# Expert phase, groups of one full tile and one few-row tile (MIXED): how the Activation queue advances the counts `x_hi` and `a_hi` for the tile it does not round

A Trainium2 kernel in raw Bass, reviewed for correctness before it was run.

## The reference

~~~python
import math
import jax, jax.numpy as jnp
from jax import lax
import numpy as np
D_MODEL = 2048
BATCH = 1
SEQ = 1024
DEPTH = 1
DEC_BATCH = 8
DEC_SEQ = 16
PAST_LEN = 512
CHUNK = 64
Q_BLOCK = 128
EPS = 1e-6
D_CONV = D_MODEL // 2
CONV_WIDTH = 3
D_ATTN = D_MODEL - D_CONV
N_HEADS = 8
HEAD_DIM = D_ATTN // (2 * N_HEADS)
V_DIM = 2 * HEAD_DIM
D_PROJ = 3 * D_CONV + 3 * D_ATTN
SPLITS = (D_CONV, 2 * D_CONV, 3 * D_CONV, 3 * D_CONV + D_ATTN, 3 * D_CONV + 2 * D_ATTN)
N_GROUPS = 4
EXPERTS_PER_GROUP = 8
N_EXPERTS = N_GROUPS * EXPERTS_PER_GROUP
TOP_K = 2
D_EXPERT = 512
kernel_name = "hymba_conv_diffattn_hiermoe_stream_step"
def rms_norm(x, g):
    xf = x.astype(jnp.float32)
    y = xf * lax.rsqrt(jnp.mean(xf * xf, axis=-1, keepdims=True) + EPS)
    return (y * g.astype(jnp.float32)).astype(x.dtype)
def diff_lambda(lq1, lk1, lq2, lk2, lam_init):
    f = jnp.float32
    return (jnp.exp(jnp.sum(lq1.astype(f) * lk1.astype(f)))
            - jnp.exp(jnp.sum(lq2.astype(f) * lk2.astype(f))) + lam_init)
def diff_attend(q, k, v, mask, lam):
    s = jnp.einsum('bqhmd,bkhmd->bmhqk', q, k).astype(jnp.float32) * (HEAD_DIM ** -0.5)
    if mask is not None:
        s = jnp.where(mask, s, -jnp.inf)
    p = jax.nn.softmax(s, axis=-1)
    a = p[:, 0] - lam * p[:, 1]
    return jnp.einsum('bhqk,bkhe->bqhe', a.astype(v.dtype), v)
def prompt_diff_attention(q, k, v, lam):
    B, T = q.shape[:2]
    nb = T // Q_BLOCK
    qb = q.reshape(B, nb, Q_BLOCK, N_HEADS, 2, HEAD_DIM).transpose(1, 0, 2, 3, 4, 5)
    k_chunk = jnp.arange(T) // CHUNK
    def one(args):
        i, qi = args
        q_chunk = (i * Q_BLOCK + jnp.arange(Q_BLOCK)) // CHUNK
        mask = k_chunk[None, :] <= q_chunk[:, None]
        return diff_attend(qi, k, v, mask, lam)
    o = lax.map(one, (jnp.arange(nb), qb))
    return o.transpose(1, 0, 2, 3, 4).reshape(B, T, N_HEADS, V_DIM)
def short_conv(b_gate, c_gate, x_in, prev, conv_w):
    u = c_gate * x_in
    u_ext = jnp.concatenate([prev, u], axis=1)
    T = u.shape[1]
    y = sum(conv_w[j] * u_ext[:, j:j + T] for j in range(CONV_WIDTH))
    return b_gate * y, u_ext[:, -(CONV_WIDTH - 1):]
def mixer_sublayer(x, conv_prev, k_past, v_past, norm_g, w_in, conv_w, lam, lam_init, head_norm, w_out):
    B, T = x.shape[:2]
    z = rms_norm(x, norm_g) @ w_in
    b_gate, c_gate, x_in, q, k, v = jnp.split(z, SPLITS, axis=-1)
    q = q.reshape(B, T, N_HEADS, 2, HEAD_DIM)
    k = k.reshape(B, T, N_HEADS, 2, HEAD_DIM)
    v = v.reshape(B, T, N_HEADS, V_DIM)
    a, conv_state = short_conv(b_gate, c_gate, x_in, conv_prev, conv_w)
    if k_past is None:
        o = prompt_diff_attention(q, k, v, lam)
    else:
        o = diff_attend(q, jnp.concatenate([k_past, k], axis=1),
                        jnp.concatenate([v_past, v], axis=1), None, lam)
    o = (rms_norm(o, head_norm) * (1.0 - lam_init)).reshape(B, T, D_ATTN)
    y = jnp.concatenate([a, o], axis=-1) @ w_out
    return x + y, k, v, conv_state
def hier_moe(h, w_rg, b_rg, w_re, b_re, w_ei, w_eo):
    B, T, D = h.shape
    n = B * T
    f32 = jnp.float32
    hf = h.reshape(n, D)
    lg = (hf @ w_rg).astype(f32) + b_rg.astype(f32)
    pg = jax.nn.softmax(lg, axis=-1)
    g = jnp.argmax(lg, axis=-1)
    gate_g = jnp.take_along_axis(pg, g[:, None], axis=-1)
    le = ((hf @ w_re).astype(f32) + b_re.astype(f32)).reshape(n, N_GROUPS, EXPERTS_PER_GROUP)
    le_g = jnp.take_along_axis(le, g[:, None, None], axis=1)[:, 0]
    top_v, top_i = lax.top_k(le_g, TOP_K)
    w_tok = gate_g * jax.nn.softmax(top_v, axis=-1)
    eid = (g[:, None] * EXPERTS_PER_GROUP + top_i).reshape(-1)
    tok = jnp.repeat(jnp.arange(n), TOP_K)
    order = jnp.argsort(eid)
    tok_s = tok[order]
    w_s = w_tok.reshape(-1)[order]
    sizes = jnp.bincount(eid, length=N_EXPERTS).astype(jnp.int32)
    xs = hf[tok_s]
    gu = lax.ragged_dot(xs, w_ei, sizes)
    gate, up = jnp.split(gu, 2, axis=-1)
    ys = lax.ragged_dot(jax.nn.silu(gate) * up, w_eo, sizes)
    y = jnp.zeros_like(hf).at[tok_s].add(ys * w_s[:, None].astype(ys.dtype))
    return y.reshape(B, T, D)
def setup_inputs(seed: int = 0) -> dict:
    key = jax.random.key(seed)
    ks = jax.random.split(key, 24)
    nrm = lambda k, s, sc: jax.random.normal(k, s, jnp.float32) * sc
    L = DEPTH
    return {
        "x_prompt": nrm(ks[0], (BATCH, SEQ, D_MODEL), 1.0),
        "x_sample": nrm(ks[1], (DEC_BATCH, DEC_SEQ, D_MODEL), 1.0),
        "cache_k": nrm(ks[2], (L, DEC_BATCH, PAST_LEN, N_HEADS, 2, HEAD_DIM), 1.0),
        "cache_v": nrm(ks[3], (L, DEC_BATCH, PAST_LEN, N_HEADS, V_DIM), 1.0),
        "state_conv": nrm(ks[4], (L, DEC_BATCH, CONV_WIDTH - 1, D_CONV), 1.0),
        "norm_mix": 1.0 + nrm(ks[5], (L, D_MODEL), 0.02),
        "w_in": nrm(ks[6], (L, D_MODEL, D_PROJ), D_MODEL ** -0.5),
        "conv_w": nrm(ks[7], (L, CONV_WIDTH, D_CONV), CONV_WIDTH ** -0.5),
        "lambda_q1": nrm(ks[8], (L, HEAD_DIM), 0.1),
        "lambda_k1": nrm(ks[9], (L, HEAD_DIM), 0.1),
        "lambda_q2": nrm(ks[10], (L, HEAD_DIM), 0.1),
        "lambda_k2": nrm(ks[11], (L, HEAD_DIM), 0.1),
        "head_norm": 1.0 + nrm(ks[12], (L, V_DIM), 0.02),
        "w_out": nrm(ks[13], (L, D_MODEL, D_MODEL), D_MODEL ** -0.5),
        "norm_ffn": 1.0 + nrm(ks[14], (L, D_MODEL), 0.02),
        "w_router_group": nrm(ks[15], (L, D_MODEL, N_GROUPS), D_MODEL ** -0.5),
        "b_router_group": nrm(ks[16], (L, N_GROUPS), 0.01),
        "w_router_expert": nrm(ks[17], (L, D_MODEL, N_EXPERTS), D_MODEL ** -0.5),
        "b_router_expert": nrm(ks[18], (L, N_EXPERTS), 0.01),
        "w_expert_in": nrm(ks[19], (L, N_EXPERTS, D_MODEL, 2 * D_EXPERT), D_MODEL ** -0.5),
        "w_expert_out": nrm(ks[20], (L, N_EXPERTS, D_EXPERT, D_MODEL), D_EXPERT ** -0.5),
        "norm_final": 1.0 + nrm(ks[21], (D_MODEL,), 0.02),
    }
def reference(x_prompt, x_sample, cache_k, cache_v, state_conv, norm_mix, w_in, conv_w,
              lambda_q1, lambda_k1, lambda_q2, lambda_k2, head_norm, w_out, norm_ffn,
              w_router_group, b_router_group, w_router_expert, b_router_expert,
              w_expert_in, w_expert_out, norm_final):
    hp, hs = x_prompt, x_sample
    kp_l, vp_l, cp_l, ks_l, vs_l, cs_l = [], [], [], [], [], []
    for l in range(DEPTH):
        lam_init = 0.8 - 0.6 * math.exp(-0.3 * l)
        lam = diff_lambda(lambda_q1[l], lambda_k1[l], lambda_q2[l], lambda_k2[l], lam_init)
        zero_conv = jnp.zeros((hp.shape[0], CONV_WIDTH - 1, D_CONV), hp.dtype)
        hp, kp, vp, cp = mixer_sublayer(hp, zero_conv, None, None, norm_mix[l], w_in[l], conv_w[l],
                                        lam, lam_init, head_norm[l], w_out[l])
        hp = hp + hier_moe(rms_norm(hp, norm_ffn[l]), w_router_group[l], b_router_group[l],
                           w_router_expert[l], b_router_expert[l], w_expert_in[l], w_expert_out[l])
        hs, ksn, vsn, csn = mixer_sublayer(hs, state_conv[l], cache_k[l], cache_v[l], norm_mix[l], w_in[l],
                                           conv_w[l], lam, lam_init, head_norm[l], w_out[l])
        hs = hs + hier_moe(rms_norm(hs, norm_ffn[l]), w_router_group[l], b_router_group[l],
                           w_router_expert[l], b_router_expert[l], w_expert_in[l], w_expert_out[l])
        kp_l.append(kp); vp_l.append(vp); cp_l.append(cp)
        ks_l.append(ksn); vs_l.append(vsn); cs_l.append(csn)
    y_prompt = rms_norm(hp, norm_final)
    y_sample = rms_norm(hs, norm_final)
    k_prompt = jnp.stack(kp_l)
    v_prompt = jnp.stack(vp_l)
    conv_prompt = jnp.stack(cp_l)
    k_sample = jnp.stack(ks_l)
    v_sample = jnp.stack(vs_l)
    conv_sample = jnp.stack(cs_l)
    return (y_prompt, y_sample, k_prompt, v_prompt, conv_prompt, k_sample, v_sample, conv_sample)
_drawn_inputs = setup_inputs
def setup_inputs(seed=0):
    import zlib
    import numpy as np
    out = dict(_drawn_inputs(seed))
    spreads = {}
    factors = {'lambda_k1': 6.625,
     'lambda_q2': 6.894,
     'head_norm': 9.5,
     'b_router_group': 15.372,
     'b_router_expert': 14.56,
     'norm_final': 7.59,
     'norm_ffn': 3.838}
    for name, (base, spread) in spreads.items():
        noise = np.random.default_rng([zlib.crc32(name.encode()), seed]).standard_normal(out[name].shape)
        drawn = base * np.exp(spread * noise) if base else spread * noise
        out[name] = __import__('jax').numpy.asarray(drawn.astype(out[name].dtype))
    for name, factor in factors.items():
        out[name] = (out[name] * factor).astype(out[name].dtype)
    return out
~~~

## The kernel before

This version failed with a semaphore race:

~~~text
SemaphoreRace: Activation (I-12178) increments semaphore 148:e_x_hi from 16 to 20 and is not ordered after DVE (I-13029)'s wait for it >= 15, which can be met by Activation (I-11882) (incremented it to 15) and also by this update: on hardware the wait may pass after either.
~~~

Parts that the change does not touch are left out, as marked.

~~~python
from contextlib import ExitStack
import numpy as np
import concourse.bass as bass
from concourse import mybir
F32 = mybir.dt.float32
F32R = mybir.dt.float32r
I32 = mybir.dt.int32
U32 = mybir.dt.uint32
ALU = mybir.AluOpType
ACT = mybir.ActivationFunctionType
AX = mybir.AxisListType
ds = bass.ds
P = 128
D = 2048
PROMPT = 1024
STREAMS = 8
NEW = 16
PAST = 512
TOK = PROMPT + STREAMS * NEW
NT = TOK // P
KT = D // P
HALF = KT // 2
NB = 3
BLK = TOK // NB
DC = D // 2
CH = DC // P
HEADS = 8
DH = 64
VD = 128
SCALE = DH ** -0.5
LAM_INIT = 0.8 - 0.6
EPS = 1e-6
MASKED = -1e30
GROUPS = 4
PER = 8
EXPERTS = GROUPS * PER
TOPK = 2
DE = 512
NR = GROUPS + EXPERTS
GROUP = 2 * P
MAXG = TOPK * TOK // GROUP + EXPERTS - 1
SLOT_GROUPS = MAXG + 3
BIG = 1e30
NO_ROW = 1 << 20
SL = 3
RAW = 6
AHEAD = 4
class Ctx:
    def __init__(self, nc, io):
        self.nc, self.io, self.in_use = nc, io, []
        self.passed = nc.alloc_semaphore("passed")
    def sem(self, name):
        self.in_use.append(self.nc.alloc_semaphore(name))
# ... lines 54 to 65 left out
def phase_turn(c, hT_hi, hT_lo, z, chunks_of_weights):
    nc, io, sem = c.nc, c.io, c.sem
    XS = 4
    with ExitStack() as mem:
        x = mem.enter_context(nc.sbuf_tensor("n_x", [P, XS, D], F32))
        ssq = mem.enter_context(nc.sbuf_tensor("n_ssq", [P, NT], F32))
        rstd = mem.enter_context(nc.sbuf_tensor("n_rstd", [P, NT], F32))
        lw = mem.enter_context(nc.sbuf_tensor("n_lw", [P, 8], F32))
# ... lines 74 to 79 left out
        PIECES = (range(0, 5), range(5, 10), range(10, KT))
        tp = mem.enter_context(nc.psum_tensor("n_tp", [P, 4, 512], F32))
# ... lines 82 to 203 left out
def weight_chunks(c, tag, w_raw, w_hi, w_lo):
# ... lines 205 to 212 left out
    def split_half(pool, n, half):
# ... lines 214 to 223 left out
        pool.tensor_tensor(w_lo[:, part, :], w_raw[:, part, :], w_hi[:, part, :], ALU.subtract).then_inc(split[half], 1)
    def products(pe, n, half, z, x_hi, x_lo, blocks=range(NB)):
        pe.wait_ge(split[half], n + 2)
        for b in blocks:
# ... lines 228 to 230 left out
            for j in range(HALF):
                k = half * HALF + j
                xk = k % x_hi.shape[1]
                out = z[:, b, 0:BLK]
                pe.matmul(out, w_hi[:, k, :], x_hi[:, xk, cols], start=(k == 0), stop=False)
                pe.matmul(out, w_hi[:, k, :], x_lo[:, xk, cols], start=False, stop=False)
                mm = pe.matmul(out, w_lo[:, k, :], x_hi[:, xk, cols], start=False, stop=(k == KT - 1))
            if half == 1:
                mm.then_inc(z_done[b], 1)
        if half == 0:
            mm.then_inc(half0_used, 1)
    def first_products(pe, b, ks, z, x_hi, x_lo):
        cols = slice(b * BLK, (b + 1) * BLK)
        out = z[:, b, 0:BLK]
        for k in ks:
            if k % HALF == 0:
                pe.wait_ge(split[k // HALF], 2)
            pe.matmul(out, w_hi[:, k, :], x_hi[:, k, cols], start=(k == 0), stop=False)
            pe.matmul(out, w_hi[:, k, :], x_lo[:, k, cols], start=False, stop=False)
            mm = pe.matmul(out, w_lo[:, k, :], x_hi[:, k, cols], start=False, stop=(k == KT - 1))
            if k == HALF - 1 and b == NB - 1:
                mm.then_inc(half0_used, 1)
# ... lines 253 to 255 left out
def phase_project(c, hT_hi, hT_lo, z, chunks_of_weights, st):
    nc, io, sem = c.nc, c.io, c.sem
    NCONV = 3 * CH
    with ExitStack() as mem:
        def sb(name, shape, dt=F32):
            return mem.enter_context(nc.sbuf_tensor(name, shape, dt))
# ... lines 262 to 269 left out
        tp = mem.enter_context(nc.psum_tensor("p_tp", [P, NB, 512], F32))
        t_ps = mem.enter_context(nc.psum_tensor("p_t", [P, 2, 512], F32))
# ... lines 272 to 278 left out
        NQ = NCONV + CH
        N = NQ + 2 * CH
        tr = slice(0, 3 * P)
        with nc.Block() as block:
# ... lines 283 to 345 left out
            def _(dve):
# ... lines 347 to 349 left out
                STEPS = 12
# ... lines 351 to 482 left out
class Streams:
    KB, VB = 3, 2
    HALF_OF_ROWS = HALF * TOK
    def __init__(self, c):
# ... lines 487 to 489 left out
        with ExitStack() as mem:
            def sb(name, shape):
                return mem.enter_context(nc.sbuf_tensor(name, shape, F32))
# ... lines 493 to 520 left out
def phase_decode(c, st, projected, q_heads, k_heads, v_heads, head_loaded):
    nc, io, sem = c.nc, c.io, c.sem
    HG = 4
    G = HEADS // HG
    KEYS = PAST + NEW
    PT = PAST // P
    W = 2 * NEW
    with ExitStack() as mem:
        def sb(name, shape, dt=F32):
            return mem.enter_context(nc.sbuf_tensor(name, shape, dt))
# ... lines 531 to 536 left out
        t_ps = mem.enter_context(nc.psum_tensor("d_t", [P, 2, 512], F32))
        s_ps = mem.enter_context(nc.psum_tensor("d_s", [P, G, 1024], F32))
        at_ps = mem.enter_context(nc.psum_tensor("d_at_ps", [P, 512], F32))
        o_ps = mem.enter_context(nc.psum_tensor("d_o_ps", [P, 512], F32))
# ... lines 541 to 709 left out
def phase_attend(c, o_hi, o_lo, q, k_rows, v, head_loaded, streams_stored, first_weights, z):
    nc, io, sem = c.nc, c.io, c.sem
    QT = PROMPT // P
    BF16 = mybir.dt.bfloat16
    ORDER = (7, 0, 6, 1, 5, 2, 4, 3)
    TILES = HEADS * QT
    PAIRS = TILES // 2
    PER_HEAD = QT // 2
    SLOTS = 3
    BIG, SMALL = 0, 1
    COLS = (HEADS + 1) * QT
    BATCHES = ((0, 3), (3, 5), (5, 6), (6, 8))
    SQUARES = {PER_HEAD * h + 5: h for h in range(HEADS - 1)}
    ROOTS = {PER_HEAD * (h1 - 1) + 6: n for n, (_, h1) in enumerate(BATCHES[:-1])}
    SCALES = {15: HEADS, 16: 0, 18: 1, 19: 2, 23: 3, 24: 4, 27: 5}
    SCALED = {h: n + 1 for n, h in enumerate(SCALES.values())}
    OUTS = ((HEADS, 0), (HEADS, 1), (0, 0), (0, 1), (1, 0), (1, 1), (2, 0), (2, 1), (3, 0), (3, 1), (4, 0), (4, 1), (5, 0), (5, 1))
    FIRST_OUT = 16
    LAST_OUTS = ((6, 0), (6, 1), (7, 0), (7, 1))
    FIRST_UNITS = 2
    ROUNDED, LEFT = {26: 0, 30: 1}, {28: 0, 31: 1}
    UNIT_HEADS = first_weights.QK * FIRST_UNITS
    OUTS_OF_UNITS = 2 + 2 * UNIT_HEADS
# ... lines 733 to 742 left out
    with ExitStack() as mem:
        def sb(name, shape, dt=F32):
            return mem.enter_context(nc.sbuf_tensor(name, shape, dt))
# ... lines 746 to 757 left out
        s_big = mem.enter_context(nc.psum_tensor("a_s_big", [P, 2, PROMPT], F32))
        s_small = mem.enter_context(nc.psum_tensor("a_s_small", [P, 2, PROMPT // 2], F32))
        t_ps = mem.enter_context(nc.psum_tensor("a_t", [P, 512], F32))
        o_ps = mem.enter_context(nc.psum_tensor("a_o_ps", [P, 512], F32))
# ... lines 762 to 1070 left out
def phase_mix_out(c, a_hi, a_lo, o_hi, o_lo, weights, z):
    nc, io, sem = c.nc, c.io, c.sem
    WC = 4 * P
    NCH = D // WC
    QK = 2
    NQ = KT // QK
    BEGUN = 2
    LOADED = 4
    AK = 2
    FIRST = (NT + 1) // 2
    PASSES = (tuple(range(FIRST)), tuple(range(FIRST, NT)))
    ROUNDS = 2 * NCH
    with ExitStack() as mem:
        def sb(name, shape, dt=F32):
            return mem.enter_context(nc.sbuf_tensor(name, shape, dt))
# ... lines 1086 to 1095 left out
        mem.enter_context(nc.psum_tensor("m_z_place", [P, FIRST, WC], F32))
        tp = mem.enter_context(nc.psum_tensor("m_tp", [P, 2, 4, P], F32))
        lg_ps = mem.enter_context(nc.psum_tensor("m_lg", [P, 512], F32))
# ... lines 1099 to 1116 left out
        def cat(k, t):
            cols = slice(t * P, (t + 1) * P)
            if k < CH:
                return o_hi[:, k, cols], o_lo[:, k, cols]
            return a_hi[:, k - CH, cols], a_lo[:, k - CH, cols]
        def rows_of(dram, v, s):
            t = tiles(v)[s]
# ... lines 1124 to 1129 left out
        with nc.Block() as block:
# ... lines 1131 to 1230 left out
            def _(act):
                for n in range(CH // AK):
                    part = slice(n * AK, (n + 1) * AK)
                    act.dma_start(a_hi[:, part, :].bitcast(F32), io.conv_hi[part, :, :].rearrange("c p n -> p c n")).then_inc(conv_loaded[n], 16)
                    act.dma_start(a_lo[:, part, :].bitcast(F32), io.conv_lo[part, :, :].rearrange("c p n -> p c n")).then_inc(conv_loaded[n], 16)
                for v in range(ROUNDS):
# ... lines 1237 to 1259 left out
UIN, UOUT = KT // 2, D // 512
BLOCK_OF = (0, 2, 1, 3)
FEW = P // 2
SMALL, FULL, MIXED, PAIR = 1, 2, 3, 4
FIELDS = 6
# ... lines 1265 to 1271 left out
def phase_experts(c, raw, raw_loaded, x_back, w_hi, w_lo, rows_back, rows_loaded):
    nc, io, sem = c.nc, c.io, c.sem
    UN = UIN + UOUT
    KE = DE // P
    SPL = 4
    NP = TOPK * NT
    LEAD = 3
    with ExitStack() as mem:
        def sb(name, shape, dt=F32):
            return mem.enter_context(nc.sbuf_tensor(name, shape, dt))
# ... lines 1282 to 1290 left out
        with ExitStack() as once:
            def first(name, shape, dt=F32):
                return once.enter_context(nc.sbuf_tensor(name, shape, dt))
# ... lines 1294 to 1320 left out
        gu_ps = mem.enter_context(nc.psum_tensor("e_gu", [P, 4, 512], F32))
        t_ps = mem.enter_context(nc.psum_tensor("e_t", [P, 2, 512], F32))
        y_ps = mem.enter_context(nc.psum_tensor("e_y_ps", [P, 2, 512], F32))
# ... lines 1324 to 1326 left out
        idx_ready, row_idx_ready = sem("e_idx_ready"), sem("e_row_idx_ready")
        x_loaded, x_turned, x_hi, x_kept = sem("e_x_loaded"), sem("e_x_turned"), sem("e_x_hi"), sem("e_x_kept")
        a_turned, a_hi, a_kept = sem("e_a_turned"), sem("e_a_hi"), sem("e_a_kept")
        half_done, silu_done, act_ready = sem("e_half_done"), sem("e_silu_done"), sem("e_act_ready")
        first_done, y_kept, y_stored = sem("e_first_done"), sem("e_y_kept"), sem("e_y_stored")
        HC = DE // 2
# ... lines 1333 to 1364 left out
        with nc.Block() as block:
# ... lines 1366 to 1495 left out
            def _(pe):
# ... lines 1497 to 1513 left out
                S = SLOT_GROUPS
# ... lines 1515 to 1525 left out
                def body(g):
# ... lines 1527 to 1533 left out
                    def out_half(b, r, n, h):
                        s, m = (UIN + b) % SPL, b * n + r
                        for a_part, w_part in ((aT_hi, w_hi), (aT_hi, w_lo), (aT_lo, w_hi)):
                            if b == 0:
                                if a_part is aT_hi:
                                    pe.wait_ge(a_hi, 2 * (g + here) + 2 * r + h + 1)
                                else:
                                    pe.wait_ge(a_kept, 2 * (g + here) + 2 * r + h + 2)
# ... lines 1542 to 1557 left out
                    def up_and_first(n, few):
# ... lines 1559 to 1570 left out
                        PASSES = ((xT_hi, w_hi), (xT_hi, w_lo), (xT_lo, w_hi))
# ... lines 1572 to 1714 left out
                        out_first(3, 0, 5)
                        out_few(1, 1, 1, 6)
                        pe.sem_inc(first_done, 4)
                    def out_few(r, i, bank, kept):
                        units = [UIN + 2 * i + h for h in range(2)]
                        for u in units:
                            pe.wait_ge(raw_loaded[u % RAW], 32 * g + 16 * (u // RAW) + 16)
                        pe.wait_ge(y_kept, 4 * (g + here) + kept + 1)
                        pe.wait_ge(a_kept, 2 * (g + here) + 2 * r + 3)
                        for k in range(KE):
                            for h, u in enumerate(units):
                                mm = pe.matmul(y_ps[side(h), bank, :], aT[:, k % 2, side(k // 2)], raw[:, u % RAW, k * 512:(k + 1) * 512],
                                               start=(k == 0), stop=(k == KE - 1))
                                if k == KE - 2 and r == 0:
                                    mm.then_inc(used[u % SPL], 1)
                                if k == KE - 1:
                                    mm.then_inc(lo_done[u % RAW], 2 - r)
                    def group(kind):
                        if kind == SMALL:
                            up_small()
                            pe.wait_ge(x_loaded, 32 * (g + 2))
                            turn_rows(g + 1, g + here + 1, 0, (0,))
                            turn_act_few(0)
                            turn_rows(g + 1, g + here + 1, 0, (1, 2, 3))
                            for i in range(UOUT // 2):
                                out_few(0, i, i, i)
                        elif kind == MIXED:
                            up_and_first(2, True)
                        else:
                            up_and_first(tiles_of(kind), False)
                            out_rest(tiles_of(kind))
                    by_kind(pe, g, group)
                all_groups(pe, body)
            def unit_used(eng, g, u):
                eng.wait_ge(used[u % SPL], 3 * g + u // SPL + 2)
            def quad(part, r, q):
                return part[:, r, 4 * q:4 * q + 4, :]
            def bank(ps, b):
                return ps[:, b, :].rearrange("p (a b) -> p a b", a=4)
            @block.scalar
            def _(act):
                def split_hi(g, u):
                    r, s = u % RAW, u % SPL
                    act.wait_ge(raw_loaded[r], 32 * g + 16 * (u // RAW) + 16)
                    act.wait_ge(used[s], 3 * g + u // SPL + 1)
                    act.activation(w_hi[:, s, :], raw[:, r, :], ACT.Copy).then_inc(hi_done, 1)
                def copy_whole(g, u):
                    r, s = u % RAW, u % SPL
                    act.wait_ge(raw_loaded[r], 32 * g + 16 * (u // RAW) + 16)
                    act.wait_ge(used[s], 3 * g + u // SPL + 1)
                    act.activation(rows_back[:, 0, s, :], raw[:, r, :], ACT.Copy).then_inc(lo_done[r], 2)
                def keep_rows_hi(tile, r, quads):
                    for q in quads:
                        act.wait_ge(x_turned, 4 * tile + q + 1)
                        act.activation(quad(xT_hi, r, q), bank(t_ps, q % 2), ACT.Copy).then_inc(x_hi, 1)
                for r in range(2):
                    act.activation(x[:, r, :].rearrange("p (a b) -> p a b", b=P), c.ident[:].unsqueeze(1).to_broadcast([P, KT, P]), ACT.Copy,
                                   scale=0.0).then_inc(x_cleared, 1)
                act.wait_ge(gaps_ready, 1)
                act.activation(x4[:], d4[:], ACT.Exp).then_inc(exps_done, 1)
                split_hi(0, 0)
                act.wait_ge(gaps_ready, 2)
                act.activation(ex[:], wsum[:], ACT.Exp).then_inc(exps_done, 1)
                act.activation(act_warm[:], c.eps[:], ACT.Silu).then_inc(warmed, 1)
                for u in range(1, AHEAD):
                    split_hi(0, u)
                act.wait_ge(plan_ready, 1)
                act.wait_ge(first_ready, 2)
                keep_rows_hi(0, 0, range(4))
                def body(g):
                    here = pairs(act, g)
                    def product_done(u):
                        act.wait_ge(lo_done[u % RAW], 4 * g + 2 * (u // RAW) + 3)
                    def silu_few(r):
                        product_done(UIN - 1)
                        c.hold(act)
                        act.activation(sg[:, r, 0:HC], gu_ps[:, 2 * r, 0:HC], ACT.Silu, scale=column_twice(g, 1, r)).then_inc(silu_done, 2)
                    def activate_small():
                        silu_few(0)
                        act.sem_inc(a_hi, 2)
                        keep_rows_hi(g + here + 1, 0, range(4))
                    def activate(n, few):
                        def silu(r, h):
                            if r == n - 1 and h == 1:
                                unit_used(act, g, UIN - 1)
                            else:
                                act.wait_ge(half_done, g + 2 * here + 2 * r + h + 1)
                            c.hold(act)
                            act.activation(sg[:, r, h * HC:(h + 1) * HC], gu_ps[:, 2 * r + h, 0:HC], ACT.Silu,
                                           scale=column(g, r, 3)).then_inc(silu_done, 1)
                        def keep_act_hi(r, h):
                            act.wait_ge(a_turned, 2 * (g + here) + 2 * r + h + 1)
                            act.activation(aT_hi[:, r, 2 * h:2 * h + 2, :], gu_ps[:, 2 * r + h, 0:2 * P].rearrange("p (a b) -> p a b", a=2),
                                           ACT.Copy).then_inc(a_hi, 1)
                        if few:
                            silu(0, 0)
                            silu(0, 1)
                            silu_few(1)
                            keep_act_hi(0, 0)
                            keep_act_hi(0, 1)
                            act.sem_inc(a_hi, 2)
                            keep_rows_hi(g + here + n, 0, range(4))
                            return
                        for r in range(n):
                            for h in range(2):
                                silu(r, h)
                        if n == 2:
                            keep_act_hi(0, 0)
                            keep_act_hi(0, 1)
                        keep_act_hi(n - 1, 0)
                        keep_rows_hi(g + here + n, 0, (0, 1))
                        keep_act_hi(n - 1, 1)
                        keep_rows_hi(g + here + n, 0, (2, 3))
                    def keep(n, begin):
                        for b in range(UOUT):
                            for r in range(n):
                                m = b * n + r
                                if r == n - 1:
                                    unit_used(act, g, UIN + b)
                                else:
                                    act.wait_ge(first_done, 4 * here + b + 1)
                                c.hold(act)
                                act.activation(y[:, r, BLOCK_OF[b] * 512:(BLOCK_OF[b] + 1) * 512], y_ps[:, m % 2, :], ACT.Copy,
                                               scale=column(g, r, 2)).then_inc(y_kept, 1)
                            begin(g + 1, b)
                    def keep_half(begin):
                        for i in range(UOUT // 2):
                            for b in (2 * i, 2 * i + 1):
                                unit_used(act, g, UIN + b)
                                c.hold(act)
                                act.activation(y[:, 0, BLOCK_OF[b] * 512:(BLOCK_OF[b] + 1) * 512], y_ps[:, (b + i) % 2, :], ACT.Copy,
                                               scale=column(g, 0, 2)).then_inc(y_kept, 1)
                                if i == 0:
                                    begin(g + 1, b)
                            for h in range(2):
                                product_done(UIN + 2 * i + h)
                            c.hold(act)
                            act.activation(y[:, 1, i * 512:(i + 1) * 512], y_ps[:, i, :], ACT.Copy,
                                           scale=column_twice(g, 0, 1)).then_inc(y_kept, 2)
                            if i == 1:
                                begin(g + 1, 2)
                                begin(g + 1, 3)
                    def keep_small(begin):
                        for i in range(UOUT // 2):
                            begin(g + 1, i)
                            for h in range(2):
                                product_done(UIN + 2 * i + h)
                            c.hold(act)
                            act.activation(y[:, 0, i * 512:(i + 1) * 512], y_ps[:, i, :], ACT.Copy,
                                           scale=column_twice(g, 0)).then_inc(y_kept, 2)
                        for u in range(UOUT // 2, UOUT):
                            begin(g + 1, u)
                    def group(kind):
                        n = tiles_of(kind)
                        if kind == PAIR:
                            for q in range(4):
                                act.wait_ge(x_turned, 4 * (g + here + 1) + q + 1)
                                act.activation(quad(xT_hi, 1, q), second_bank(q).rearrange("p (a b) -> p a b", a=4), ACT.Copy).then_inc(x_hi, 1)
                        if kind == MIXED:
                            act.sem_inc(x_hi, 4)
                        if kind == SMALL:
                            activate_small()
                            act.sem_inc(hi_done, UN - AHEAD)
                        else:
                            for u in range(AHEAD, UN - 1):
                                split_hi(g, u)
                            activate(n, kind == MIXED)
                            split_hi(g, UN - 1)
                        act.wait_ge(y_free, g + 1)
                        c.hold(act)
                        def keep_and_begin(begin):
                            if kind == SMALL:
                                keep_small(begin)
                            elif kind == MIXED:
                                keep_half(begin)
                            else:
                                keep(n, begin)
                        with act.If(kind_of(act, g + 1) != SMALL):
                            keep_and_begin(split_hi)
                        with act.Else():
                            keep_and_begin(copy_whole)
                            act.sem_inc(hi_done, AHEAD)
                        act.wait_ge(table_loaded, 16)
                        act.wait_ge(twice_loaded, 64)
                    by_kind(act, g, group)
                all_groups(act, body)
            @block.vector
            def _(dve):
                def split_lo(g, u, done=1):
                    r, s = u % RAW, u % SPL
                    dve.wait_ge(hi_done, UN * g + u + 1)
                    dve.tensor_tensor(w_lo[:, s, :], raw[:, r, :], w_hi[:, s, :], ALU.subtract).then_inc(lo_done[r], done)
                def keep_rows_lo(tile, r, quads):
                    for q in quads:
                        dve.wait_ge(x_hi, 4 * tile + q + 1)
                        dve.tensor_copy(xT[:, 4 * q:4 * q + 4, :], bank(t_ps, q % 2)[:, :, 0:FEW]).then_inc(x_exact, 1)
                        dve.tensor_tensor(quad(xT_lo, r, q), bank(t_ps, q % 2), quad(xT_hi, r, q), ALU.subtract).then_inc(x_kept, 1)
                steps = [0]
                def then(ins):
                    steps[0] += 1
                    ins.then_inc(step, 1)
                    dve.wait_ge(step, steps[0])
                def tt(out, a, b, op):
                    then(dve.tensor_tensor(out, a, b, op))
                def over_last(v, n):
                    return v.unsqueeze(2).to_broadcast([P, NT, n])
                def over_tiles(v, n):
                    return v.unsqueeze(1).to_broadcast([P, NT, n])
                e_no = nums[:, 0:EXPERTS]
                def first_best(best, index, onehot, scores, n):
                    then(dve.tensor_reduce(best, scores, AX.X, ALU.max))
                    tt(onehot, scores, over_last(best, n), ALU.is_equal)
                    then(dve.tensor_scalar(onehot, onehot, -64.0, 64.0, ALU.mult, ALU.add))
                    tt(onehot, onehot, over_tiles(e_no[:, 0:n], n), ALU.add)
                    then(dve.tensor_reduce(index, onehot, AX.X, ALU.min))
                    tt(onehot, over_tiles(e_no[:, 0:n], n), over_last(index, n), ALU.is_equal)
                dve.wait_ge(consts, 1)
                then(dve.tensor_copy(nums[:], ints[:]))
                first_best(gm[:], e1[:], oh4[:], lg[:, :, 0:GROUPS], GROUPS)
                dve.tensor_tensor(d4[:], lg[:, :, 0:GROUPS], over_last(gm[:], GROUPS), ALU.subtract).then_inc(gaps_ready, 1)
                then(dve.tensor_scalar(oh4[:], oh4[:], -1.0, BIG, ALU.add, ALU.mult))
                tt(le[:].rearrange("p t (g e) -> p t g e", g=GROUPS), lg[:, :, GROUPS:NR].rearrange("p t (g e) -> p t g e", g=GROUPS),
                   oh4[:].unsqueeze(3).to_broadcast([P, NT, GROUPS, PER]), ALU.add)
                first_best(m1[:], e1[:], oh1[:], le[:], EXPERTS)
                then(dve.scalar_tensor_tensor(le[:], oh1[:], -2 * BIG, le[:], ALU.mult, ALU.add))
                first_best(m2[:], e2[:], oh2[:], le[:], EXPERTS)
                dve.tensor_tensor(both[:], oh1[:], oh2[:], ALU.add).then_inc(chosen, 1)
                dve.tensor_tensor(wsum[:], m2[:], m1[:], ALU.subtract).then_inc(gaps_ready, 1)
                dve.wait_ge(consts, 13)
                then(dve.tensor_copy(thr[:], thr_i[:]))
                then(dve.memset(carry[:, 0, :], 0.0))
                dve.wait_ge(exps_done, 2)
                then(dve.tensor_reduce(gs[:], x4[:], AX.X, ALU.add))
                then(dve.tensor_scalar(wsum[:], ex[:], 1.0, None, ALU.add))
                tt(gs[:], gs[:], wsum[:], ALU.mult)
                wv = rows[:].bitcast(F32)
                then(dve.reciprocal(gs[:], gs[:]))
                then(dve.tensor_copy(wv[:, 0:NT, 2], gs[:]))
                tt(wv[:, NT:NP, 2], gs[:], ex[:], ALU.mult)
                for k in range(TOPK):
                    then(dve.tensor_copy(wv[:, k * NT:(k + 1) * NT, 3], c.rstd[:]))
                dve.wait_ge(summed, 1)
                before = y_ps[:, 0, 0:NT * EXPERTS].rearrange("p (t e) -> p t e", t=NT)
                total = y_ps[:, 1, 0:NT * EXPERTS].rearrange("p (t e) -> p t e", t=NT)
                for t in range(1, NT):
                    tt(carry[:, t, :], carry[:, t - 1, :], total[:, t - 1, :], ALU.add)
                tt(count_of[:], carry[:, NT - 1, :], total[:, NT - 1, :], ALU.add)
                tt(over[:], count_of[:].unsqueeze(2).to_broadcast([P, EXPERTS, NT]), thr[:].unsqueeze(1).to_broadcast([P, EXPERTS, NT]), ALU.is_gt)
                then(dve.tensor_reduce(groups_of[:], over[:], AX.X, ALU.add))
                then(dve.tensor_tensor_scan(end[:], ones[:, 0:EXPERTS], groups_of[:], 0.0, ALU.mult, ALU.add))
                tt(start[:], end[:], groups_of[:], ALU.subtract)
                then(dve.tensor_scalar(start[:], start[:], float(GROUP), None, ALU.mult))
                tt(place[:], carry[:], before, ALU.add)
                tt(place[:], place[:], over_tiles(start[:], EXPERTS), ALU.add)
                tt(eq[:], place[:], oh1[:], ALU.mult)
                then(dve.tensor_reduce(pos_f[:, 0:NT], eq[:], AX.X, ALU.add))
                tt(eq[:], place[:], oh2[:], ALU.mult)
                then(dve.tensor_reduce(pos_f[:, NT:NP], eq[:], AX.X, ALU.add))
                dve.tensor_copy(pos[:], pos_f[:]).then_inc(slots_ready, 1)
                then(dve.tensor_copy(group_no[:], part_i[:]))
# ... lines 1975 to 2019 left out
                def body(g):
# ... lines 2021 to 2037 left out
                    def activate(n, few):
# ... lines 2039 to 2042 left out
                        def keep_act_lo(r, h):
                            dve.wait_ge(a_hi, 2 * (g + here) + 2 * r + h + 1)
                            dve.tensor_tensor(aT_lo[:, r, 2 * h:2 * h + 2, :], gu_ps[:, 2 * r + h, 0:2 * P].rearrange("p (a b) -> p a b", a=2),
                                              aT_hi[:, r, 2 * h:2 * h + 2, :], ALU.subtract).then_inc(a_kept, 1)
# ... lines 2047 to 2065 left out
                    def group(kind):
                        if kind == PAIR:
                            for q in range(4):
                                dve.wait_ge(x_hi, 4 * (g + here + 1) + q + 1)
                                dve.tensor_tensor(quad(xT_lo, 1, q), second_bank(q).rearrange("p (a b) -> p a b", a=4), quad(xT_hi, 1, q),
                                                  ALU.subtract).then_inc(x_kept, 1)
# ... lines 2072 to 2096 left out
def phase_final(c, early, first_rows, first_loaded):
    nc, io, sem = c.nc, c.io, c.sem
    DEEP = 3
    HD = D // 2
    NE, NF = len(early), len(first_rows)
    with ExitStack() as mem:
        def sb(name, shape, dt=F32):
            return mem.enter_context(nc.sbuf_tensor(name, shape, dt))
# ... lines 2105 to 2107 left out
        junk = mem.enter_context(nc.psum_tensor("f_junk", [P, 2, HD], F32))
# ... lines 2109 to 2189 left out
class MixWeights:
    QK, WC = 2, 4 * P
    def __init__(self, c, mem):
        nc, shape = c.nc, [P, 2, self.QK, self.WC]
        self.raw = mem.enter_context(nc.sbuf_tensor("m_w_raw", shape, F32))
        self.hi, self.lo = (mem.enter_context(nc.sbuf_tensor(f"m_w_{n}", shape, F32R)) for n in ("hi", "lo"))
# ... lines 2196 to 2221 left out
def build(nc, io):
    io.chunks = nc.dram_tensor("chunks", (3 * CH, P, TOK), F32).ap()
    io.conv_hi, io.conv_lo = (nc.dram_tensor(name, (CH, P, TOK), F32).ap() for name in ("conv_hi", "conv_lo"))
    io.o_new = nc.dram_tensor("o_new", (STREAMS * NEW, DC), F32).ap()
    io.x1 = nc.dram_tensor("x1", (TOK, D), F32).ap()
    io.xg = nc.dram_tensor("xg", (TOK, D), F32).ap()
    io.slots = nc.dram_tensor("slots", (SLOT_GROUPS * GROUP, FIELDS), I32).ap()
    io.expert_rows = nc.dram_tensor("expert_rows", (TOPK * TOK, D), F32).ap()
    with ExitStack() as stack:
        c = Ctx(nc, io)
        def sb(name, shape, dt=F32):
            return stack.enter_context(nc.sbuf_tensor(name, shape, dt))
# ... lines 2234 to 2239 left out
        with ExitStack() as mem:
            hT_hi = mem.enter_context(nc.sbuf_tensor("hT_hi", [P, KT, TOK], F32R))
            hT_lo = mem.enter_context(nc.sbuf_tensor("hT_lo", [P, KT, TOK], F32R))
            w_raw = mem.enter_context(nc.sbuf_tensor("p_w_raw", [P, KT, P], F32))
            w_hi, w_lo = (mem.enter_context(nc.sbuf_tensor(f"p_w_{n}", [P, KT, P], F32R)) for n in ("hi", "lo"))
            c.gain = mem.enter_context(nc.sbuf_tensor("gain", [P, KT], F32))
            c.rstd_row = mem.enter_context(nc.sbuf_tensor("rstd_row", [P, TOK], F32))
            c.gain_kept = c.sem("gain_kept")
            z = mem.enter_context(nc.psum_tensor("p_z", [P, NB, 512], F32))
            chunks_of_weights = weight_chunks(c, "p", w_raw, w_hi, w_lo)
            with ExitStack() as later:
                streams.k[0] = later.enter_context(nc.sbuf_tensor("d_k0", [P, PAST // P, DC], F32))
            c.taps = mem.enter_context(nc.sbuf_tensor("taps", [P, CH, 2 * STREAMS + 3], F32))
            phase_turn(c, hT_hi, hT_lo, z, chunks_of_weights)
            projected = phase_project(c, hT_hi, hT_lo, z, chunks_of_weights, streams)
        with ExitStack() as mem:
            def cat(name):
                return mem.enter_context(nc.sbuf_tensor(name, [P, CH, TOK], F32R))
            with ExitStack() as later:
                later.enter_context(nc.sbuf_tensor("a_in_front", [P, 2 * CH * TOK + 6 * 2 * 4 * P + 6 * PROMPT], F32))
                q, k_rows = (later.enter_context(nc.sbuf_tensor(f"a_{n}", [P, 2, PROMPT], F32)) for n in ("q", "k"))
                v = later.enter_context(nc.sbuf_tensor("a_v", [P, 2, PROMPT // P, VD], F32))
# ... lines 2262 to 2265 left out
            with ExitStack() as later:
                z = later.enter_context(nc.psum_tensor("m_z", [P, (NT + 1) // 2, weights.WC], F32))
            phase_attend(c, o_hi, o_lo, q, k_rows, v, head_loaded, streams_stored, weights, z)
            a_hi, a_lo = cat("a_hi"), cat("a_lo")
            phase_mix_out(c, a_hi, a_lo, o_hi, o_lo, weights, z)
        c.clear_semaphores()
        with ExitStack() as mem:
            c.group_expert = mem.enter_context(nc.sbuf_tensor("group_expert", [1, SLOT_GROUPS], I32))
            c.group_count = mem.enter_context(nc.sbuf_tensor("group_count", [1, 1], I32))
            c.group_pairs = mem.enter_context(nc.sbuf_tensor("group_pairs", [1, SLOT_GROUPS], I32))
            c.group_kind = mem.enter_context(nc.sbuf_tensor("group_kind", [1, SLOT_GROUPS], I32))
            raw = mem.enter_context(nc.sbuf_tensor("expert_raw", [P, RAW, D], F32))
            x_back = mem.enter_context(nc.sbuf_tensor("x_back", [P, D], F32))
            raw_loaded = c.sems("raw_loaded", RAW)
            with ExitStack() as weights:
                w_hi, w_lo = (weights.enter_context(nc.sbuf_tensor(f"e_w_{n}", [P, AHEAD, D], F32R)) for n in ("hi", "lo"))
            rows_back = mem.enter_context(nc.sbuf_tensor("rows_back", [P, TOPK, AHEAD, D], F32))
# ... lines 2283 to 2286 left out
def kernel(x_prompt, x_sample, cache_k, cache_v, state_conv, norm_mix, w_in, conv_w, lambda_q1, lambda_k1, lambda_q2,
# ... lines 2288 to 2311 left out
    for name in arrays:
        arrays[name] = np.ascontiguousarray(arrays[name])
        tensors[name] = nc.dram_tensor(name, arrays[name].shape, F32, kind="ExternalInput").ap()
    outs = dict(y_all=(TOK, D), k_all=(TOK, DC), v_all=(TOK, DC), conv_all=(2 + 2 * STREAMS, DC))
    for name, shape in outs.items():
        tensors[name] = nc.dram_tensor(name, shape, F32, kind="ExternalOutput").ap()
# ... lines 2318 to 2328 left out
~~~

## The change

In a MIXED group the second tile has few rows and is multiplied in exact fp32, so the Scalar engine makes no rounded halves for it. The counts `x_hi` and `a_hi` must still advance by a whole tile, because every engine computes its waits from `g + here`. The change makes the Activation queue wait until its own rounding copies have completed before it adds the skipped tile's counts. The bare increments then always land after the real ones.

~~~diff
--- before.py
+++ after.py
@@ -1811,8 +1811,9 @@
                             silu(0, 1)
                             silu_few(1)
                             keep_act_hi(0, 0)
                             keep_act_hi(0, 1)
+                            act.wait_ge(a_hi, 2 * (g + here) + 2)
                             act.sem_inc(a_hi, 2)
                             keep_rows_hi(g + here + n, 0, range(4))
                             return
                         for r in range(n):
@@ -1870,8 +1871,9 @@
                             for q in range(4):
                                 act.wait_ge(x_turned, 4 * (g + here + 1) + q + 1)
                                 act.activation(quad(xT_hi, 1, q), second_bank(q).rearrange("p (a b) -> p a b", a=4), ACT.Copy).then_inc(x_hi, 1)
                         if kind == MIXED:
+                            act.wait_ge(x_hi, 4 * (g + here + 1))
                             act.sem_inc(x_hi, 4)
                         if kind == SMALL:
                             activate_small()
                             act.sem_inc(hi_done, UN - AHEAD)
~~~

## The check

The check is the build for the chip, then a run in the instruction-level simulator with its race detector on. The run must end, and the outputs must be finite and agree with the reference within bounds. The ways it can end:

A. it passes
B. a data race: two accesses to the same memory (SBUF, PSUM or DRAM) that nothing orders, a PSUM bank conflict among them
C. a semaphore race: a wait that different increments can meet, or an increment or clear that is not ordered with a wait and can change what the wait sees
D. deadlock or hang: instructions wait on each other for ever, whether the build finds the cycle, the simulator stops, or the run times out
E. NaN or inf turns up in an output or on the way
F. wrong values: finite, but they differ from the reference by more than the check allows
G. a read of memory that was never written or still holds another tile's data, or an access out of bounds
H. the build refuses the kernel: no space, an operand or instruction that the hardware rules do not allow, or a check of the builder such as low-precision accumulation
I. the chip stops the program with an error

## The review, before the run

**Cause of the earlier report.** `act.sem_inc(x_hi, 4)` is a sequencer operation, while `keep_rows_hi` increments `x_hi` when an `activation` completes. The Trainium skill's PSUM page says the sequencer waits only for dispatch of earlier engine instructions, not for their completion. The bare +4 could therefore land while the count was 14, giving 18 and releasing DVE's wait for 15 before quad 2 was rounded. The report fits: 16 to 20 means `g + here = 3`, and 15 is `4 * 3 + 2 + 1`.

**`x_hi` count.**
- The prologue `keep_rows_hi(0, 0, range(4))` gives 4.
- SMALL and FULL add 4 each. PAIR adds 4 + 4, and MIXED adds 4 (bare) + 4.
- On entry to a group the value is therefore `4 * (g + here + 1)`, exactly the new threshold.
- Every increment needed comes from an ACT activation already issued, or from an earlier bare add that this queue has passed. The wait cannot hang.

**`a_hi` count.**
- FULL and SMALL add 2, PAIR adds 4, and MIXED adds 1 + 1 + 2.
- Before `keep_act_hi(0, 0)` the value is `2 * (g + here)`. After both copies it is +2, which is the new threshold.
- DVE's `keep_act_lo` waits for +1 and +2, and the activations now meet both before the bare +2 can land.

**Does ordering after the increment suffice?** The bare add is still not ordered after DVE's wait itself. It is ordered after the increment that first meets that wait, so the wait has only one possible releaser. The ordinary loop already depends on this: the activation taking `x_hi` to 16 is not ordered behind DVE's wait for 15, and it was not reported.

**Other bare increments on ACT.**
- `act.sem_inc(a_hi, 2)` in `activate_small`: after a FULL or PAIR group PE has waited `a_hi` and `a_kept`, after a MIXED group `a_kept`, which DVE raises after its own waits for `a_hi`, and ACT has then waited `unit_used(act, g, UIN + b)`. It is ordered.
- `act.sem_inc(hi_done, AHEAD)`: after a non-SMALL group it follows `unit_used` for `UIN + 3`. PE used that unit only after DVE had waited `hi_done` for it. It is ordered.
- `act.sem_inc(hi_done, UN - AHEAD)` follows the previous bare add on the same queue, except possibly in group 0.

**Rest of the MIXED path that is visible.**
- `y_ps` banks: `keep_half` drains b0/bank 0, b1/bank 1, few0/bank 0, b2/bank 1, b3/bank 0, few1/bank 1.
- `y_kept` rises by 1, 2, 4, 5, 6, 8 over a base of `4 * (g + here) + 2`.
- `out_first(3, 0, 5)` waits for +6, which is few0 drained. `out_few(1, 1, 1, 6)` waits for +7, which is b2 drained. Both are exact.
- `a_kept` for `out_few(1, ...)` is `2 * (g + here) + 5`, consistent with four increments over a base of 1.
- `lo_done` gets `2 - r` = 1 from PE and 1 from `split_lo`, and `product_done` needs both.
- `pe.sem_inc(first_done, 4)` comes after `y_kept` waits that follow ACT's waits on any earlier PAIR group.

**Build, memory and numerics.** The wait expressions have the same form as existing ones such as `4 * (g + here + 1) + q + 1`. No operand, buffer or layout changes, and no arithmetic changes.

**Least trusted.** `up_and_first(2, True)` and DVE's MIXED branch are not shown. The earlier run stopped near the start of a MIXED group. Had an earlier one run through, its `a_hi` add, issued right behind the copies, should have been reported. The later MIXED steps are therefore probably new to the detector. A bare increment of `half_done` or `x_kept` there could repeat the pattern. So could a few-row product that increments `lo_done` before PE has waited for `split_lo`.

Chances: A 56%, B 9%, C 17%, D 5%, E 1%, F 7%, G 2%, H 2%, I 1%.

Forecast: A

## The result

The version passed the check. It also gave the right result on a Trainium2 chip.

## Why

**What the earlier report fixes.** The race was on `e_x_hi`, with an Activation update taking it from 16 to 20. Of the printed increments of `x_hi`, only `act.sem_inc(x_hi, 4)` adds four. On entry to a group the count is `4 * (g + here + 1)`: the prologue gives 4 and each tile before adds 4. So 16 means `g + here = 3`, and DVE's wait for 15 is quad 2 of the newest tile, `4 * 3 + 2 + 1`.

The increments to 15 and 16 ride on `activation(...).then_inc(x_hi, 1)`, which fires at completion. The bare add is a sequencer operation. The Trainium skill's PSUM page says such an increment can fire while an earlier engine instruction is still in flight. With the count at 14, the bare add makes 18, and DVE's wait for 15 passes before quad 2 of `xT_hi` is written. DVE would then subtract a stale half.

**Why the `x_hi` wait closes it.** `act.wait_ge(x_hi, 4 * (g + here + 1))` holds the Activation queue until all four rounding copies have completed. When the bare add issues, the count is already 16, so each DVE wait up to 16 has been met by its own activation. The bare add need not follow DVE's wait itself. It must follow the increment that meets that wait, and the passing run shows the detector accepts this.

**Why it cannot hang.** Every printed increment of `x_hi` comes from this same queue, and all those needed for 16 were issued earlier. One more in the threshold, `4 * (g + here + 1) + 1`, would wait for an increment that only this queue could make later, and it would stop for ever. One less would leave the fourth copy able to race again. Putting the wait after the add would order nothing. These three variants were not run.

**The `a_hi` wait.** The count is `2 * (g + here)` before `keep_act_hi(0, 0)`, and the two copies add one each. `act.wait_ge(a_hi, 2 * (g + here) + 2)` is met exactly when both have completed, and only then does `act.sem_inc(a_hi, 2)` run. DVE's `keep_act_lo` waits for +1 and +2. Without the wait, a bare +2 on a count of +0 would release both waits before either half of `aT_hi` was written.

**Later waits keep their numbers.** After the bare adds, `x_hi` is `4 * (g + here + 2)`, the base that `keep_rows_hi(g + here + n, ...)` with n = 2 needs. `a_hi` has advanced by four for two tiles. No increment was added or removed, so the arithmetic in every other wait is unchanged.

**The other bare adds on this queue.** In `activate_small`, `act.sem_inc(a_hi, 2)` follows no rounding copy of its own group. Earlier copies lie behind the previous group's `unit_used` or `product_done` waits. `act.sem_inc(hi_done, AHEAD)` after a group that is not SMALL follows `unit_used` of that group's last output unit, which needs the splits of that unit. The pass agrees with both.

**What the evidence does not settle.** No run has only one of the two new waits. The report names `x_hi` alone, so the need for the `a_hi` wait rests on the same reasoning and not on a report. The report also does not say why 15 was named and not 13 or 14. One possible reason is that `bank(t_ps, q % 2)` is used again for quads 2 and 3, which would order the first two waits earlier.

## On a chip

The version also gave the right result on a Trainium2 chip, so the pass is not left standing alone. A simulator pass by itself would leave open what the chip does. A right result on the chip does not prove that a bare increment could never arrive early under another timing; that rests on the two waits in the code.

## The review in hindsight

The review was right, and the deciding step was: "It is ordered after the increment that first meets that wait, so the wait has only one possible releaser." It did not demand that the bare add follow DVE's wait itself. It supported this with the ordinary loop, where the activation that makes 16 is not ordered behind the wait for 15 and was not reported. The counts, `4 * (g + here + 1)` for `x_hi` on entry and `2 * (g + here)` for `a_hi` before its two copies, with every increment needed already issued on this queue, settled that neither new wait can hang.

It also asked whether the next bare increment would repeat the fault, and checked `activate_small` and the two `hi_done` adds. Its remaining 17% for a semaphore race went to later MIXED steps that the earlier run had probably not reached, which was a fair reserve.

One small weakness: for `hi_done` it wrote "except possibly in group 0" and went on. A SMALL group 0 would make `UN - AHEAD` the first `hi_done` add after the prologue's `split_hi` calls, with the waits of the prologue's `keep_rows_hi(0, 0, range(4))` and those in `activate_small` between them.

## What to carry to other kernels

When one count is raised by completing engine instructions and then by a bare `sem_inc` behind them on the same queue, program order alone does not order the two. Make the queue wait for the exact value that its own earlier instructions will produce before it issues the bare add. Check that value against the sum of all earlier increments for every kind of group: too low can leave the race, and too high stops a queue that is the only producer. After curing a reported case, look for the same pair on every other count in the branch, since the report names only one.
